# A change to a kernel

A Trainium2 kernel in raw Bass. Each change is traced through the code before it is run; then its result is given, and at the end why.

## The inputs

From the reference program:

~~~python
D_MODEL = 1024
BATCH = 1
SEQ = 256
DEPTH = 2
CTX_LEN = 256
GRID_W = 64
N_MOD = 6
RMS_EPS = 1e-6
NEG_INF = -1e30
D_POOL = D_MODEL // 2
POOL_WINDOWS = (2, 4, 8, 16)
D_POOL_GROUP = D_POOL // len(POOL_WINDOWS)
NA_HEAD_DIM = 64
D_NA = D_MODEL - D_POOL
NA_HEADS = D_NA // NA_HEAD_DIM
WIN_R = 8
WIN_C = 16
D_IN_EVEN = D_POOL + 3 * D_NA
RW_HEAD = 64
RW_HEADS = D_MODEL // RW_HEAD
DECAY_LORA = 64
AAA_LORA = 64
GATE_LORA = 128
GN_EPS = 64e-5
D_FF = 4 * D_MODEL
HEAD_DIM = 64
ROPE_DIM = HEAD_DIM // 4
ROPE_THETA = 500000.0
NORM_EPS = 1e-6
NEG_INF_2 = -1e30
FORCE_SCORE = 1e6
MOBA_HEADS = D_MODEL // (2 * HEAD_DIM)
MOBA_BLOCK = 256
MOBA_TOPK = 3
MOBA_QCHUNK = 32
DIFF_HEADS = D_MODEL // (4 * HEAD_DIM)
DIFF_VDIM = 2 * HEAD_DIM
DIFF_QCHUNK = 128
MOBA_W = MOBA_HEADS * HEAD_DIM
DIFF_QK_W = DIFF_HEADS * 2 * HEAD_DIM
DIFF_V_W = DIFF_HEADS * DIFF_VDIM
EVEN_IN = 3 * MOBA_W + 2 * DIFF_QK_W + DIFF_V_W
EVEN_MIX = MOBA_W + DIFF_V_W
NSA_GROUP = 4
CMP_BLOCK = 32
def setup_inputs(seed=0):
    out = dict(first_inputs(seed))
    for name, value in second_inputs(seed + 1).items():
        if name != "x":
            out[name + "_2"] = value
    return out
def setup_inputs(seed=0):
    import zlib
    import numpy as np
    out = dict(_drawn_inputs(seed))
    spreads = {}
    factors = {'ev_rpb': 8.0,
     'rw_w1': 8.0,
     'rw_w2': 8.0,
     'rw_a0': 3.521,
     'rw_a1': 4.479,
     'rw_a2': 4.112,
     'rw_kk': 3.099,
     'rw_lnb': 8.0,
     'norm1_g_2': 8.0,
     'norm2_g_2': 4.039,
     'final_g_2': 2.894,
     'ev_lambda_2': 8.0,
     'ev_subln_g_2': 8.0,
     'od_cmp_pos_2': 6.59,
     'od_cmp_b1_2': 8.0,
     'od_cmp_b2_2': 8.0,
     'moe_bg_2': 8.0,
     'moe_be_2': 8.0}
    for name, (base, spread) in spreads.items():
        noise = np.random.default_rng([zlib.crc32(name.encode()), seed]).standard_normal(out[name].shape)
        drawn = base * np.exp(spread * noise) if base else spread * noise
        out[name] = jnp.asarray(drawn.astype(out[name].dtype))
    for name, factor in factors.items():
        out[name] = (out[name] * factor).astype(out[name].dtype)
    return out
~~~

## The kernel

This version passes the check below. Parts that the changes do not touch are left out, as marked.

~~~python
import numpy as np
import concourse.bass as bass
from concourse import mybir
from contextlib import ExitStack
FP32 = mybir.dt.float32
FP32R = mybir.dt.float32r
INT32 = mybir.dt.int32
ALU = mybir.AluOpType
ACT = mybir.ActivationFunctionType
AX = mybir.AxisListType
P = 128
D = 1024
KT = D // P
SEQ = 256
CTX, X = 0, 1
HD = 64
# ... lines 17 to 22 left out
PAIRS = KT
# ... lines 24 to 68 left out
        for lv in range(1, LEVELS):
# ... lines 70 to 155 left out
    taken = dict.fromkeys(g, 0)
# ... lines 157 to 223 left out
        self.own = (None, 0)
        self.counter = None
        self.at_block = 0
        self.taken = {}
# ... lines 228 to 231 left out
    def step(self, *event, by=1, sem=None):
        s = sem or self.counter
        self.count[s] = self.count.get(s, 0) + by
        self.own = (s, self.count[s])
        if event:
            self.mark(*event)
        return self.semaphore(s), by
    def mark(self, *event):
        assert event not in self.events.at, event
        self.events.at[event] = self.own
    def wait_ge(self, name, value):
        if name is not None and self.reached.get(name, 0) < value:
            self.reached[name] = value
            self.eng.wait_ge(self.semaphore(name), value)
def bass_two_blocks(nc, weights, consts, params, small, bias, pool_inv, x_t, out_t, events):
    ctx = ExitStack()
    with ctx:
# ... lines 249 to 253 left out
        def after(*event):
            if not events.known:
                return None, 0
            return events.known[event]
# ... lines 258 to 264 left out
        ps = ctx.enter_context(nc.psum_tensor("banks", [P, 8, 512], FP32))
        def cn(name, a=0, w=None, rows=slice(0, P)):
            at, width = CONST_COLS[name]
            return CN[rows, at + a:at + (a + w if w else width)]
        def pr(name, a=0, w=None, rows=slice(0, P)):
            at, width = PARAM_COLS[name]
            return PR[rows, at + a:at + (a + w if w else width)]
        def area(at, *dims):
            n = int(np.prod(dims))
            assert at + n <= ARENA, (at, dims)
            v = arena[:, at:at + n]
            if len(dims) == 1:
                return v
            names = "abcd"[:len(dims)]
            return v.rearrange(f"p ({' '.join(names)}) -> p {' '.join(names)}", **dict(zip(names, dims)))
        def psum(bank, a=0, w=512, rows=slice(0, P)):
            return ps[rows, bank, a:a + w]
# ... lines 282 to 287 left out
        SMALL = ARENA - 6144
# ... lines 289 to 338 left out
        def take_bank(pe, key, banks=None):
            pool = banks or bank_state["open"]
            b = pool[bank_state["next"] % len(pool)]
            bank_state["next"] += 1
            if bank_state["holder"][b] is not None:
                pe.wait_ge(*after("taken", *bank_state["holder"][b]))
            bank_state["holder"][b] = key
            events.where[key] = b
            return b
        def bank_of(key):
            return events.where_known.get(key, 0)
# ... lines 350 to 545 left out
        def load_table(act, fn):
            act.wait_ge(*after("consts"))
            act.wait_ge(*act.own)
            nc.scalar.activation(TOUCH[:, 0:1], cn("eps", 0, 1), fn).then_inc(*act.step())
# ... lines 550 to 651 left out
        def scaled_vector(v, key, m, half, seg, x=XT):
# ... lines 653 to 693 left out
        def normed_residual_vector(v, key, m, half, seg, x=XT):
# ... lines 695 to 796 left out
                        ins = nc.tensor.transpose(psum(b, i * P, P, slice(0, w)), S[:, u % 3, col:col + w], cn("ident"))
# ... lines 798 to 819 left out
        def att_vector(v, A, between={}):
# ... lines 821 to 845 left out
            def weights(u):
# ... lines 847 to 850 left out
                nc.vector.reciprocal(M[:, u % 3, 9:9 + k], M[:, u % 3, 6:6 + k]).then_inc(*v.step())
# ... lines 852 to 856 left out
                if A.subtract:
# ... lines 858 to 860 left out
                    nc.vector.scalar_tensor_tensor(s[:, c0:c0 + w], s[:, c1:c1 + w], M[:, u % 3, 10:11],
                                                   s[:, c0:c0 + w], ALU.mult, ALU.add).then_inc(*v.step())
# ... lines 863 to 874 left out
        def att_scalar(act, A):
# ... lines 876 to 885 left out
            def turned(u):
# ... lines 887 to 889 left out
                for n in range(0, len(blocks), 4):
# ... lines 891 to 897 left out
                    for i, m, w in runs:
                        nc.scalar.activation(T[0:w, u % 2, (n + i) * P:(n + i + m) * P],
                                             psum(b, i * P, m * P, slice(0, w)), ACT.Copy).then_inc(*act.step())
                    act.mark("taken", A.name, "turned", u, n // 4)
                act.mark(A.name, "T", u)
            def out(u):
                act.wait_ge(*after(A.name, "out", u))
                rows, _ = A.values(u)
                nc.scalar.activation(A.place(u), psum(bank_of((A.name, "out", u)), 0, P, rows), ACT.Copy).then_inc(*act.step("taken", A.name, "out", u))
# ... lines 907 to 927 left out
        def half(h):
            return slice(HD * (h % 2), HD * (h % 2) + HD)
# ... lines 930 to 950 left out
        def load_low_rank(g):
# ... lines 952 to 957 left out
            g.eng.dma_start(LOW["g2"], small[:, 5120:6144]).then_inc(*g.step("gate_w2", by=16, sem="gate_w2_loaded"))
            g.wait_ge(*after("read", KT - 1))
            g.eng.dma_start(SORT, small[:, 6656:6656 + N_SORT]).then_inc(*g.step("sorting", by=16, sem="sorting_loaded"))
        def pool_pool(g):
# ... lines 962 to 965 left out
            for gi in range(4):
                u = UP[:, gi]
                src, shifts = u, []
                for lv in range(gi + 1):
# ... lines 970 to 973 left out
                    nc.gpsimd.tensor_tensor(dst[:, :, lo:hi], src[:, :, lo + up:hi + up],
                                            src[:, :, lo - down:hi - down], ALU.add).then_inc(*g.step())
# ... lines 976 to 989 left out
        def pool_scalar(act):
            act.stage("pooling")
            for gi in range(4):
                act.wait_ge(*after("pool", gi))
                b = bank_of(("pool", gi))
                nc.scalar.activation(CAT[:, :, gi, :], psum(b).rearrange("p (s t) -> p s t", t=SEQ), ACT.Copy,
                                     scale=pr("pool_scale", gi, 1)).then_inc(*act.step("taken", "pool", gi))
# ... lines 997 to 1028 left out
        def ev_in_scalar(act):
            act.stage("project_ev_in")
            act.wait_ge(*after("pads"))
            for n in range(8):
                EV_IN.high(act, n + EV_IN.ahead)
                if n < 6:
                    for g in (2 * n, 2 * n + 1):
                        act.wait_ge(*after("ev_in", g))
                        nc.scalar.activation(ev_place(g), psum(bank_of(("ev_in", g))).rearrange("p (s t) -> p s t", t=SEQ),
                                             ACT.Copy).then_inc(*act.step("taken", "ev_in", g))
                else:
                    for seg in range(2):
                        act.wait_ge(*after("ev_v", n - 6, seg))
                        nc.scalar.activation(VA[:, 2 * seg:2 * seg + 2, (n - 6) * 256:(n - 5) * 256],
                                             psum(bank_of(("ev_v", n - 6, seg))).rearrange("p (t c) -> p t c", c=256),
                                             ACT.Copy).then_inc(*act.step("taken", "ev_v", n - 6, seg))
# ... lines 1045 to 1129 left out
        def mlp0_scalar(act):
            act.stage("mlp0")
            for n in range(32):
                q, r = divmod(n, 8)
                MLP0.high(act, n + MLP0.ahead)
                if r < 4:
# ... lines 1136 to 1141 left out
                    for f in tiles:
                        act.wait_ge(*after("taken", "x02_up", f))
                        nc.scalar.activation(H8[:, f % 8], H8[:, f % 8], ACT.Square).then_inc(*act.step("squared", f))
                    for f in tiles:
                        act.wait_ge(*after("squared", f))
                        nc.scalar.activation(H8_HI[:, f % 8], H8[:, f % 8], ACT.Copy).then_inc(*act.step("quarter_high", f))
                elif q == 0:
                    for g in (2 * r - 8, 2 * r - 7):
                        act.wait_ge(*after("x02_part", q, g))
                        nc.scalar.activation(YT[:, :, g, :], two(psum(bank_of(("x02_part", q, g)))), ACT.Copy).then_inc(*act.step("taken", "x02_part", q, g))
                elif q == 3:
                    for g in (2 * r - 8, 2 * r - 7):
                        act.wait_ge(*after("taken", "x02_part", q, g))
                        nc.scalar.activation(squares_of("y_x02", BOTH, g), YT[:, :, g, :], ACT.Square).then_inc(
                            *act.step("square", "y_x02", CTX, g))
        def two(x):
            return x.rearrange("p (s t) -> p s t", t=SEQ)
        def mlp0_vector(v):
            v.stage("mlp0")
            for n in range(32):
# ... lines 1162 to 1167 left out
                elif q:
                    for g in (2 * r - 8, 2 * r - 7):
# ... lines 1170 to 1172 left out
                        nc.vector.tensor_tensor(y, y, two(psum(bank_of(("x02_part", q, g)))), ALU.add).then_inc(*v.step("taken", "x02_part", q, g))
# ... lines 1174 to 1206 left out
        def mlp_split_scalar(act):
            act.stage("mlp_up")
            for i in range(16):
# ... lines 1210 to 1213 left out
                for f in (2 * i, 2 * i + 1):
# ... lines 1215 to 1217 left out
                    nc.scalar.activation(RELU2[:, f % 3], RELU[:, f % 3], ACT.Square).then_inc(*act.step("relu2", f))
                for f in (2 * i, 2 * i + 1):
                    act.wait_ge(*after("relu2", f))
                    nc.scalar.activation(HID_HI[:, f], RELU2[:, f % 3], ACT.Copy).then_inc(*act.step("hidden_high", f))
            act.stage("mlp_down")
            def y_tile(g):
                act.wait_ge(*after("x12_down", g))
                src = psum(bank_of(("x12_down", g)), 0, SEQ)
                nc.scalar.activation(squares_of("y_x12", ONE, g), src, ACT.Square).then_inc(
                    *act.step("square", "y_x12", X, g))
                nc.scalar.activation(YT[:, X, g, :], src, ACT.Copy).then_inc(*act.step("taken", "x12_down", g))
# ... lines 1229 to 1248 left out
        RR = area(0, KT, SEQ)
        XX = area(8192, 2, KT, SEQ)
        MIX = [area(12288, 2, KT, SEQ), area(16896, 2, KT, SEQ)]
        KK = area(16896, KT, 512)
        KR = area(20992, KT, 512)
        VP = area(25088, 8, PAIRS, HD)
        HW, HA = area(29184, 8, 2, CHUNK), area(SMALL + 5120, 8, 2, CHUNK)
        GH = area(16384, SEQ)
        LOW = {n: area(SMALL + 1024 * i, D) for i, n in enumerate(("w1", "a1", "g1", "w2", "a2", "g2"))}
# ... lines 1258 to 1260 left out
        def mixes_vector(v):
            v.stage("mixes")
            def shifted(seg):
                v.wait_ge(*after("h", "n1_1", KT - 1, seg))
                H, S = HT[:, seg], XX[:, seg]
                nc.vector.tensor_tensor(S[:, :, 1:255], H[:, :, 0:254], H[:, :, 2:256], ALU.add).then_inc(*v.step())
# ... lines 1267 to 1272 left out
            for i, (n, mu, segs) in enumerate(MIX_ORDER):
# ... lines 1274 to 1276 left out
                for k in range(KT):
                    nc.vector.scalar_tensor_tensor(MIX[i % 2][:, sg, k, :], XX[:, sg, k, :],
                                                   pr("mu", mu * KT + k, 1), HT[:, sg, k, :], ALU.mult, ALU.add).then_inc(*v.step("mix", n, k))
# ... lines 1280 to 1308 left out
        def rwv_out(q, share, copy, then):
            for jj in range(4):
# ... lines 1311 to 1314 left out
                for late in range(2):
                    src = psum(b, 0, 512, half(late)).rearrange("p (t a o i) -> p t a o i", t=2, o=2, i=HD)
                    dst = VP[:, 4 * seg:4 * seg + 4].rearrange("p (t c) a i -> p t c a i", c=2)[:, :, late, 2 * jj:2 * jj + 2]
# ... lines 1318 to 1321 left out
                    q.mark("wv_out", share)
                q.stage("removal_key")
                then(jj)
        def root_of(t):
# ... lines 1326 to 1335 stand in the diff
            def context_sums(g):
                if g == 3:
                    x_sums_tensor(pe, "n1_1", [CTX])
                    pe.stage("project_wr")
            project_tensor(pe, "wr", "wr", lambda k: MIX[0][:, X, k, :], lambda k: [("mix", "r", k)], [X], "project_wr",
# ... lines 1341 to 1354 left out
            def kk_sums():
                b = take_bank(pe, ("kk_sum",), [6])
                for t in range(KT):
                    pe.wait_ge(*after("kk_squares", t))
                    ins = nc.tensor.matmul(psum(b, 0, 512, slice(0, 16)), head_rows(t), root_of(t), start=(t == 0),
                                           stop=(t == KT - 1))
                ins.then_inc(*pe.step("kk_sum"))
            def kk_spread(tiles):
# ... lines 1363 to 1369 stand in the diff
                j = next_block(pe, "wv")
                for seg in range(2):
                    if (jj, seg) == (3, 1):
                        wkv_tensor(pe, 1)
                        pe.stage("project_wv")
                    b = take_bank(pe, ("wv", jj, seg), range(6))
                    for t in range(2):
                        for k in range(KT):
                            ins = nc.tensor.matmul(psum(b, t * SEQ, SEQ), MIX[0][:, seg, k, t * P:(t + 1) * P],
# ... lines 1379 to 1390 left out
        def features_scalar(act):
            def squares(tiles):
                for t in tiles:
                    act.wait_ge(*after("wk_out", t))
                    nc.scalar.activation(root_of(t), KR[:, t], ACT.Square, scale=pr("kk", t, 1)).then_inc(*act.step("kk_squares", t))
# ... lines 1396 to 1412 left out
            def after_block(jj):
                if jj == 0:
                    act.wait_ge(*after("low_g"))
                    nc.scalar.activation(GH, psum(bank_of(("low_g",)), 0, SEQ), ACT.Sigmoid).then_inc(*act.step("taken", "low_g"))
                    load_table(act, ACT.Sqrt)
                    act.wait_ge(*after("taken", "kk_sum"))
                    nc.scalar.activation(HEAD_ROOT, HEAD_ROOT, ACT.Sqrt).then_inc(*act.step("kk_root"))
                elif jj == 1:
                    wkv_scalar(act, first=True)
            rwv_out(act, 0, act_copy, after_block)
        HEAD_ROOT = area(30208, 512)[0:16]
        SPREAD = area(31232, D)[0:16]
        def kk_root_vector(v):
# ... lines 1426 to 1432 stand in the diff
            v.wait_ge(*after("low_g"))
            v.wait_ge(*v.own)
            for t in tiles:
                v.wait_ge(*after("kk_spread", t))
                nc.vector.scalar_tensor_tensor(KK[:, t], KR[:, t], pr("kk", t, 1), psum(bank_of(("kk_spread", t))),
# ... lines 1438 to 1440 left out
        WK = {}
# ... lines 1442 to 1447 left out
        for n in ("E", "A", "L", "BN", "C", "S"):
            WK[n] = area(at, 2, PAIRS, 64)
# ... lines 1450 to 1452 left out
        def slots_area(at, *dims):
            n = int(np.prod(dims))
            assert at + n <= N_SLOTS * SLOT
            return ring[:, at:at + n].rearrange("p (a b c) -> p a b c", a=dims[0], b=dims[1], c=dims[2])
# ... lines 1457 to 1462 stand in the diff
                return c
            return 3 - c if c < 4 else 11 - c
        def flat(v):
            return v.rearrange("p a b -> p (a b)")
        def bank3(key, w=64):
            return psum(bank_of(key)).rearrange("p (a b) -> p a b", b=w)
        def pairs_matmul(pe, key, terms, width=64, pairs=range(PAIRS), ready=()):
            b = take_bank(pe, key, WORK_BANKS)
# ... lines 1471 to 1486 left out
                    ins = nc.tensor.transpose(psum(b, n * P, P, slice(0, 64)), src[:, 4 * part + n, :], cn("ident"))
                ins.then_inc(*pe.step(*key, part))
        def turned_out(act, key, dst):
            for part in range(2):
                act.wait_ge(*after(*key, part))
                src = psum(bank_of(key + (part,)), 0, 512, slice(0, 64)).rearrange("p (a h i) -> p a h i", h=2, i=64)
                for h in range(2):
                    nc.scalar.activation(dst[half(h), 4 * part:4 * part + 4, :], src[:, :, h, :], ACT.Copy).then_inc(
# ... lines 1495 to 1498 left out
        def wkv_tensor(pe, part):
# ... lines 1500 to 1517 left out
            def seed(c, d):
# ... lines 1519 to 1524 left out
                nc.tensor.matmul(psum(b), cn("ident"), flat(WK["XI"][:, d]), start=True, stop=True).then_inc(
                    *pe.step("seed", c, d))
            def grow(c, d, lv):
                b, XI, Z = INVERSE_BANKS[d], WK["XI"][:, d], WK["Z"][:, d]
                pe.wait_ge(*after("z_out", c, d, lv))
                pe.wait_ge(*after("inverse_t", c, d, lv - 1))
                for p in range(PAIRS):
                    for h in range(2):
                        r = half(h)
# ... lines 1534 to 1539 stand in the diff
            if part == 1:
                for d in range(2):
                    orders("bm", 0, d, WK["B"][:, d], "beta")
                for d in range(2):
                    orders("gm", 0, d, WK["G"][:, d], "gamma")
                raws(1)
                return
            for c in range(8):
                main = c >= 4
                for lv in range(1, LEVELS):
# ... lines 1550 to 1558 left out
                    if lv in (1, 4):
                        d = 0 if lv == 1 else 1
                        AR, GM, S, cc = AR_OF[c % 2][:, d], WK["GM"][:, d], WK["S"][:, d], place_of(c, d)
                        pairs_matmul(pe, ("w", c, d),
                                     lambda p, r: ([(AR[r, p, 0:64], S[r, p, :])] if c else [])
# ... lines 1564 to 1577 stand in the diff
                    if c < 7:
                        pairs_matmul(pe, ("s", c, d),
                                     lambda p, r: [(BN[r, p, :], U[r, p, :]), (GN[r, p, :], VP[r, cc, p, :])],
                                     ready=[("u_out", c, d), ("bn_out", c, d), ("gn_out", c, d)])
                    if main:
                        pairs_matmul(pe, ("y", c, d), lambda p, r: [(S[r, p, :], AR[r, p, 64:128]),
                                                                    (U[r, p, :], BM[r, p, 64:128]),
                                                                    (VP[r, cc, p, :], GM[r, p, 64:128])],
# ... lines 1586 to 1593 left out
        def wkv_scalar(act, first):
# ... lines 1595 to 1601 left out
            def decays(c, d):
                E, L, C = (WK[n][:, d] for n in ("E", "L", "C"))
# ... lines 1604 to 1608 left out
                if c >= 4:
                    act.wait_ge(*act.own)
                    nc.scalar.activation(flat(C), flat(C), ACT.Exp, scale=-DECAY).then_inc(*act.step("decay", c, d))
            def system_out(n, dst, c, d):
# ... lines 1613 to 1618 stand in the diff
                    *act.step("inverse_t", c, d, lv))
            if first:
                sigmoids(0)
                load_table(act, ACT.Exp)
# ... lines 1623 to 1625 left out
            for c in range(8):
                ahead = c < 7
                for lv in range(1, LEVELS):
                    if lv == 3 and ahead:
                        load_table(act, ACT.Exp)
                    if lv == 1 and ahead:
                        sigmoids(c + 1)
                    for d in range(2):
# ... lines 1634 to 1639 stand in the diff
                        act.mark("bn_out", c, d)
                        turned_out(act, ("gn", c, d), WK["GN"][:, d])
# ... lines 1642 to 1649 stand in the diff
            tt, stt = nc.vector.tensor_tensor, nc.vector.scalar_tensor_tensor
            def over_steps(name, d=0):
                return pr(name, d * KT, KT).unsqueeze(2).to_broadcast([P, PAIRS, 64])
            def tokens(c, d):
                return slice(place_of(c, d) * CHUNK, place_of(c, d) * CHUNK + CHUNK)
            def x_tokens(c, d):
                return slice(tokens(c, d).start - SEQ, tokens(c, d).stop - SEQ)
            def raw_in(c):
                for n, buf, bias_name in (("w", WK["L"], "w0"), ("a", WK["A"], "a0")):
                    bias_ = pr(bias_name).rearrange("p (d a) -> p a d", d=2)
                    for part in range(2):
                        own = slice(4 * part, 4 * part + 4)
                        v.wait_ge(*after(n + "_raw", c, part))
                        tt(buf[:, :, own, :].rearrange("p d a i -> p a d i"),
                           psum(bank_of((n + "_raw", c, part))).rearrange("p (a d i) -> p a d i", d=2, i=CHUNK),
                           bias_[:, own, :].unsqueeze(3).to_broadcast([P, 4, 2, CHUNK]), add).then_inc(
                               *v.step("taken", n + "_raw", c, part))
                    v.mark(n + "_in", c)
            def running(c, d):
                E, L, C = (WK[n][:, d] for n in ("E", "L", "C"))
                v.wait_ge(*after("w_in_sig", c, d))
                nc.vector.tensor_tensor_scan(flat(C), cn("scan_keep"), flat(L), 0.0, mul, add).then_inc(*v.step())
# ... lines 1672 to 1674 left out
                else:
                    tt(E, C[:, :, 63:64].to_broadcast([P, PAIRS, 64]), C, sub).then_inc(*v.step())
                    v.wait_ge(*v.own)
                    tt(C, E, L, add).then_inc(*v.step())
                v.mark("running", c, d)
            def erased(c, d):
# ... lines 1681 to 1683 left out
                tt(AR[:, :, 0:64], kk, E, mul).then_inc(*v.step("alpha", c, d))
# ... lines 1685 to 1689 left out
                tt(E, kk, L, mul).then_inc(*v.step())
                v.wait_ge(*v.own)
                stt(flat(B), flat(E), -1.0, flat(A), mul, mul).then_inc(*v.step("beta", c, d))
            def written(c, d):
# ... lines 1694 to 1696 left out
                if main:
                    v.wait_ge(*after("decay", c, d))
                    tt(AR[:, :, 64:128], RR[:, :, x_tokens(c, d)], C, mul).then_inc(*v.step())
                v.mark("rho", c, d)
                v.wait_ge(*v.own)
                stt(E, A, 1.0, over_steps("ka"), sub, mul).then_inc(*v.step())
                v.wait_ge(*v.own)
                stt(E, E, 1.0, k, add, mul).then_inc(*v.step())
# ... lines 1705 to 1707 left out
                if main:
# ... lines 1709 to 1711 left out
                    else:
                        tt(ks, ks, E, add).then_inc(*v.step())
                tt(G, E, L, mul).then_inc(*v.step("gamma", c, d))
            def state(c, d):
# ... lines 1716 to 1718 left out
                if main:
# ... lines 1720 to 1723 left out
                        nc.vector.tensor_copy(ys, src).then_inc(*v.step("taken", "y", c, d))
                    else:
                        tt(ys, ys, src, add).then_inc(*v.step("taken", "y", c, d))
# ... lines 1727 to 1730 left out
                if c:
                    tt(S, S, bank3(("s", c, d)), add).then_inc(*v.step("taken", "s", c, d))
                    v.wait_ge(*v.own)
                    tt(S, S, end, mul).then_inc(*v.step("state", c, d))
                else:
                    tt(S, bank3(("s", c, d)), end, mul).then_inc(*v.step("taken", "s", c, d))
                    v.mark("state", c, d)
            def masked(name, c, d, dst):
                w = 128 if c >= 4 else 64
                for i, pairs in enumerate(order_parts(c)):
# ... lines 1741 to 1744 left out
                    tt(dst[:, pairs[0]:pairs[0] + n, 0:w], src, mask, mul).then_inc(*v.step("taken", name, c, d, i))
                v.mark(name + "_out", c, d)
            def first_inverse(c, d):
                XI, bm = WK["XI"][:, d], WK["BM"][:, d]
                I = cn("ident64").unsqueeze(1).to_broadcast([P, PAIRS, 64])
                first = cn("first_level", 64 * (1 - d), 64).unsqueeze(1).to_broadcast([P, PAIRS, 64])
# ... lines 1751 to 1753 left out
                tt(XI, bm[:, :, 0:64], first, mul).then_inc(*v.step())
                v.wait_ge(*v.own)
                tt(XI, XI, I, add).then_inc(*v.step("inverse_t", c, d, 0))
                v.wait_ge(*v.own)
                nc.vector.transpose(flat(WK["X"][:, d]), flat(XI)).then_inc(*v.step("inverse", c, d, 0))
# ... lines 1759 to 1764 stand in the diff
                    first_inverse(c, d)
                for d in range(2):
                    masked("gm", c, d, WK["GM"][:, d])
                if c < 7:
# ... lines 1769 to 1779 left out
            for c in range(8):
                ahead = c < 7
                for lv in range(1, LEVELS):
                    for d in range(2):
                        mask = cn("later_levels", (d * 5 + lv - 1) * 64, 64).unsqueeze(1).to_broadcast([P, PAIRS, 64])
                        v.wait_ge(*after("z", c, d, lv))
                        tt(WK["Z"][:, d], bank3(("z", c, d, lv)), mask, mul).then_inc(*v.step("taken", "z", c, d, lv))
                        v.mark("z_out", c, d, lv)
                    if ahead and lv == 2:
# ... lines 1789 to 1797 stand in the diff
                        erased(c + 1, 0)
                    if ahead and lv == 4:
# ... lines 1800 to 1805 stand in the diff
                    state(c, d)
# ... lines 1807 to 1893 stand in the diff
            b = take_bank(pe, (key + "_rot", g))
            pe.wait_ge(*after(*ready))
            nc.tensor.matmul(psum(b, 0, SEQ), cn("swap"), raw, start=True, stop=True).then_inc(*pe.step(key + "_rot", g))
        def rope_pool(g_, key, g, raw, dst, ready):
            g_.wait_ge(*after(*ready))
            nc.gpsimd.tensor_tensor(dst, raw, cn("cos"), ALU.mult).then_inc(*g_.step(key + "_cos", g))
        def rope_vector(v, key, g, raw, dst):
            v.wait_ge(*after(key + "_rot", g))
            v.wait_ge(*after(key + "_cos", g))
            nc.vector.tensor_tensor(raw, psum(bank_of((key + "_rot", g)), 0, SEQ), cn("sin"), ALU.mult).then_inc(*v.step("taken", key + "_rot", g))
            v.wait_ge(*v.own)
            nc.vector.tensor_tensor(dst, dst, raw, ALU.add).then_inc(*v.step(key + "_roped", g))
# ... lines 1906 to 1932 left out
        def ev2_scalar(act):
            act.stage("project_ev2")
            for i, (kind, n) in enumerate(E2_BLOCKS):
                EV2.high(act, i + EV2.ahead)
                if kind == "t":
                    for g in (2 * n, 2 * n + 1):
                        act.wait_ge(*after("e2", g))
                        nc.scalar.activation(RAW[:, g], psum(bank_of(("e2", g)), 0, SEQ), ACT.Copy).then_inc(*act.step("taken", "e2", g))
# ... lines 1941 to 1943 left out
                "p (a b) -> p a b", b=256), ACT.Copy).then_inc(*act.step("taken", "e2v", n))
# ... lines 1945 to 1950 left out
        def lambda_tensor(pe):
            b = take_bank(pe, ("lambda_sums",))
            pe.wait_ge(*after("lambda_products"))
            nc.tensor.matmul(psum(b, 0, 2), cn("ones"), LF[:, 0:2], start=True, stop=True).then_inc(*pe.step("lambda_sums"))
        def ev2_vector(v):
# ... lines 1956 to 1969 left out
            nc.vector.tensor_scalar(LF[:, 9:10], LF[:, 6:7], -LAMBDA_INIT, None, ALU.add).then_inc(*v.step("lambda"))
# ... lines 1971 to 2020 left out
        def subln_tensor(pe):
            pe.stage("head_norm")
            for h in range(4):
                b = take_bank(pe, ("head_sum", h))
                pe.wait_ge(*after("head_square", h))
                nc.tensor.matmul(psum(b, 0, SEQ), cn("ones"), RAW[:, h], start=True, stop=True).then_inc(*pe.step("head_sum", h))
        def subln_scalar(act):
            act.stage("head_norm")
            act.wait_ge(*act.own)
            for h in range(4):
                nc.scalar.activation(RAW[:, h], OB[:, h], ACT.Square).then_inc(*act.step("head_square", h))
            load_table(act, ACT.Sqrt)
            for h in range(4):
                act.wait_ge(*after("head_sum", h))
                nc.scalar.activation(RAW[:, 4 + h], psum(bank_of(("head_sum", h)), 0, SEQ), ACT.Sqrt,
                                     bias=cn("eps", 0, 1), scale=1.0 / P).then_inc(*act.step("taken", "head_sum", h))
        def subln_vector(v, h):
            if h == 0:
                nc.vector.tensor_scalar(LF[:, 10:11], pr("subln"), 1.0 - LAMBDA_INIT, None, ALU.mult).then_inc(*v.step())
            v.wait_ge(*after("taken", "head_sum", h))
            nc.vector.reciprocal(RAW[:, 4 + h], RAW[:, 4 + h]).then_inc(*v.step())
# ... lines 2042 to 2088 left out
        def moe_tensor(pe, l):
# ... lines 2090 to 2098 left out
                    ins = nc.tensor.transpose(psum(turned[n], (k % 4) * P, P), tile, cn("ident"))
# ... lines 2100 to 2115 left out
            nc.tensor.matmul(psum(b, 0, 4), sort_const("earlier"), G[:, 0], start=True, stop=True)
            nc.tensor.matmul(psum(b, 4, 4), sort_const("earlier"), G[:, 1], start=True, stop=False)
            nc.tensor.matmul(psum(b, 4, 4), cn("ones"), G[:, 0], start=False, stop=True)
            nc.tensor.matmul(psum(b, 8, 4), cn("ones"), G[:, 0], start=True, stop=False)
            nc.tensor.matmul(psum(b, 8, 4), cn("ones"), G[:, 1], start=False, stop=True).then_inc(*pe.step("counts", l))
# ... lines 2121 to 2168 left out
                    ins = nc.tensor.transpose(psum(b, h * P, P), AE[:, u % 3, h * P:(h + 1) * P], cn("ident"))
# ... lines 2170 to 2235 left out
        def moe_vector(v, l):
# ... lines 2237 to 2240 left out
            def step(ins):
                ins.then_inc(*v.step())
                v.wait_ge(*v.own)
            bias_ = pr("router_b", l * 20, 20)
            for t in range(2):
                v.wait_ge(*after("route", l, t))
                tt(R["logits"][:, t], psum(bank_of(("route", l, t)), 0, 20), bias_, ALU.add).then_inc(
# ... lines 2248 to 2264 left out
            step(nc.vector.tensor_reduce(R["own"], R["big"].rearrange("p t g e -> p t e g"), AX.X, ALU.add))
# ... lines 2266 to 2278 left out
            tt(R["at"], psum(b, 0, 8).rearrange("p (a b) -> p a b", b=4),
               R["starts"][:, 0:4].unsqueeze(1).to_broadcast([P, 2, 4]), ALU.add).then_inc(*v.step("taken", "counts", l))
# ... lines 2281 to 2323 left out
            tt(R["first"], R["first"], R["second"], ALU.add).then_inc(*v.step("token_weights", l))
# ... lines 2325 to 2363 left out
        def expert_residual_vector(v, l):
# ... lines 2365 to 2367 left out
            for k in range(KT):
                v.wait_ge(*after("moe_y", l, k | 1))
                nc.vector.scalar_tensor_tensor(XT[:, X, k, :], psum(k // 2, (k % 2) * SEQ, SEQ), mod_col(m, 5, k, X),
                                               XT[:, X, k, :], ALU.mult, ALU.add).then_inc(*v.step("x", f"moe{l}", X, k))
# ... lines 2372 to 2876 left out
~~~

## The check

Each version is built for the chip and then run in the instruction-level simulator with its race detector on. The run must end, and the outputs must be finite and agree with the reference within bounds. A version can fail by a data race, a semaphore race, a deadlock, NaN or inf, wrong values, a read of memory that it has not written, or a refusal by the build. The simulator fills memory that was never written with NaN and refuses most reads of bytes that still belong to an earlier tile.

## Change 1, to the kernel above

~~~diff
--- before.py
+++ after.py
@@ -1326,10 +1326,10 @@
             return area(30208 + 512 * t, 512)
         def head_rows(t):
             return cn("heads", 14 - 2 * t, 16)
-        def head_columns(t):
-            return SPREAD[:, t * P:(t + 1) * P]
-        def spread_vector(v):
-            nc.vector.tensor_copy(SPREAD.rearrange("p (a b) -> p a b", b=HD),
+        def head_columns(t, spread):
+            return spread[:, t * P:(t + 1) * P]
+        def spread_vector(v, spread):
+            nc.vector.tensor_copy(spread.rearrange("p (a b) -> p a b", b=HD),
                                   cn("ident", 0, 16, slice(0, 16)).unsqueeze(2).to_broadcast([16, 16, HD])).then_inc(*v.step())
         def features_tensor(pe):
             mv = lambda i, segs: (lambda k: MIX[i % 2][:, seg_of(segs), k, :])
@@ -1363,7 +1363,7 @@
                 for t in tiles:
                     b = take_bank(pe, ("kk_spread", t), range(6))
                     pe.wait_ge(*after("kk_inverse"))
-                    nc.tensor.matmul(psum(b), head_columns(t), HEAD_ROOT, start=True, stop=True).then_inc(
+                    nc.tensor.matmul(psum(b), head_columns(t, SPREAD), HEAD_ROOT, start=True, stop=True).then_inc(
                         *pe.step("kk_spread", t))
             pe.wait_ge(*after("mix", "v", KT - 1))
             for jj in range(4):
@@ -1426,7 +1426,7 @@
             v.wait_ge(*after("kk_sum"))
             nc.vector.tensor_scalar(HEAD_ROOT, psum(bank_of(("kk_sum",)), 0, 512, slice(0, 16)), 1e-24, None, ALU.max).then_inc(
                 *v.step("taken", "kk_sum"))
-            spread_vector(v)
+            spread_vector(v, SPREAD)
             v.wait_ge(*after("kk_root"))
             nc.vector.reciprocal(HEAD_ROOT, HEAD_ROOT).then_inc(*v.step("kk_inverse"))
         def removal_key_vector(v, tiles):
@@ -1457,6 +1457,10 @@
         for i, n in enumerate(("X", "XI", "Z", "U", "GN")):
             WK[n] = slots_area(1024 * i, 2, PAIRS, 64)
         AR_OF = [WK["AR"], slots_area(5120, 2, PAIRS, 128)]
+        VT, GATE = KK[:, :, SEQ:], KR[:, :, SEQ:]
+        RKS, YL = area(30208, KT, SEQ), area(32256, KT, SEQ)
+        YSQ = area(4096, KT, SEQ)
+        Y_ROOT, Y_SPREAD, CENTRE = area(6144, SEQ)[0:16], area(6400, D)[0:16], area(7424, P)
         WORK_BANKS, INVERSE_BANKS = [0, 1, 2, 3, 4], [5, 6]
         def place_of(c, d):
             if d == 0:
@@ -1534,6 +1538,30 @@
                         ins = nc.tensor.matmul(psum(b, p * 64, 64, r), Z[r, p, :], XI[r, p, :], start=False,
                                                stop=True, skip_group_check=True)
                 ins.then_inc(*pe.step("grown", c, d, lv))
+            def value_turned(part):
+                b = take_bank(pe, ("vt", part), WORK_BANKS)
+                I = cn("ident64")
+                for n in range(2):
+                    p = 2 * part + n
+                    for c in range(4):
+                        for h in range(2):
+                            ins = nc.tensor.matmul(psum(b, n * SEQ + c * 64, 64, half(h)), VP[half(h), 4 + c, p, :],
+                                                   I[half(h), :], start=True, stop=True)
+                ins.then_inc(*pe.step("vt", part))
+            def bonus(part):
+                b = take_bank(pe, ("bonus", part), WORK_BANKS)
+                pe.wait_ge(*after("rks", 2 * part + 1))
+                for n in range(2):
+                    ins = nc.tensor.matmul(psum(b, n * SEQ, SEQ), cn("block_ones"), RKS[:, 2 * part + n], start=True, stop=True)
+                ins.then_inc(*pe.step("bonus", part))
+            def gate(part):
+                b = take_bank(pe, ("gate", part), WORK_BANKS)
+                pe.wait_ge(*after("taken", "low_g"))
+                pe.wait_ge(*after("gate_w2"))
+                for n in range(2):
+                    t = 2 * part + n
+                    ins = nc.tensor.matmul(psum(b, n * SEQ, SEQ), LOW["g2"][:, t * P:(t + 1) * P], GH, start=True, stop=True)
+                ins.then_inc(*pe.step("gate", part))
             if part == 0:
                 raws(0)
                 return
@@ -1564,14 +1592,23 @@
                                      + [(GM[r, p, 0:64], VP[r, cc, p, :])],
                                      ready=[("gm_out", c, d), ("wv_out", 0), ("wv_out", 1)]
                                      + ([("state", c - 1, d)] if c else []))
+                    if lv < 5 and c == 7:
+                        value_turned(lv - 1)
+                        bonus(lv - 1)
                     if lv in (2, 3) and c < 7:
                         d = lv - 2
                         pairs_turned(pe, ("bn", c, d), WK["B"][:, d])
                         pairs_turned(pe, ("gn", c, d), WK["G"][:, d])
+                if c == 7:
+                    gate(0)
+                    gate(1)
                 for d in range(2):
                     XI, W = WK["XI"][:, d], WK["U"][:, d]
                     pairs_matmul(pe, ("u", c, d), lambda p, r: [(XI[r, p, :], W[r, p, :])],
                                  ready=[("w_out", c, d), ("inverse_t", c, d, LEVELS - 1)])
+                if c == 7:
+                    gate(2)
+                    gate(3)
                 for d in range(2):
                     AR, BM, GM, S, U = AR_OF[c % 2][:, d], WK["BM"][:, d], WK["GM"][:, d], WK["S"][:, d], WK["Z"][:, d]
                     BN, GN, cc = WK["BN"][:, d], WK["GN"][:, d], place_of(c, d)
@@ -1613,6 +1650,11 @@
                 act.wait_ge(*after(n, c, d))
                 nc.scalar.activation(WK[dst][:, d], bank3((n, c, d)), ACT.Copy).then_inc(*act.step("taken", n, c, d))
                 act.mark(n + "_out", c, d)
+            def gate_out(part):
+                act.wait_ge(*after("gate", part))
+                act.wait_ge(*after("gamma", 7, 1))
+                nc.scalar.activation(GATE[:, 2 * part:2 * part + 2], psum(bank_of(("gate", part))).rearrange(
+                    "p (a b) -> p a b", b=SEQ), ACT.Copy).then_inc(*act.step("taken", "gate", part))
             def inverse_out(c, d, lv):
                 act.wait_ge(*(after("inverse", c, d, lv) if lv < LEVELS - 1 else after("grown", c, d, lv)))
                 nc.scalar.activation(flat(WK["XI"][:, d]), psum(INVERSE_BANKS[d]), ACT.Copy).then_inc(
@@ -1634,6 +1676,14 @@
                         inverse_out(c, d, lv)
                     if lv in (1, 4):
                         system_out("w", "U", c, 0 if lv == 1 else 1)
+                    if lv == 1 and not ahead:
+                        load_table(act, ACT.Sqrt)
+                    if lv < 5 and not ahead:
+                        part = lv - 1
+                        act.wait_ge(*after("vt", part))
+                        act.wait_ge(*after("beta", 7, 1))
+                        nc.scalar.activation(VT[:, 2 * part:2 * part + 2], psum(bank_of(("vt", part))).rearrange(
+                            "p (a b) -> p a b", b=SEQ), ACT.Copy).then_inc(*act.step("taken", "vt", part))
                     if lv in (2, 3) and ahead:
                         d = lv - 2
                         turned_out(act, ("bn", c, d), WK["BN"][:, d])
@@ -1642,8 +1692,14 @@
                         act.mark("gn_out", c, d)
                     if lv in (2, 3) and ahead:
                         decays(c + 1, lv - 2)
+                if not ahead:
+                    for part in range(2):
+                        gate_out(part)
                 for d in range(2):
                     system_out("u", "Z", c, d)
+                if not ahead:
+                    for part in range(2, 4):
+                        gate_out(part)
         def wkv_vector(v, part):
             v.stage("recurrence")
             mul, add, sub = ALU.mult, ALU.add, ALU.subtract
@@ -1759,6 +1815,12 @@
             def turned(c, d, lv):
                 v.wait_ge(*after("grown", c, d, lv))
                 nc.vector.transpose(flat(WK["X"][:, d]), psum(INVERSE_BANKS[d])).then_inc(*v.step("inverse", c, d, lv))
+            def value_bonus(part):
+                v.wait_ge(*after("bonus", part))
+                v.wait_ge(*after("taken", "vt", part))
+                two = VT[:, 2 * part:2 * part + 2]
+                tt(two, psum(bank_of(("bonus", part))).rearrange("p (a b) -> p a b", b=SEQ), two, mul).then_inc(
+                    *v.step("taken", "bonus", part))
             def orders_out(c):
                 for d in range(2):
                     masked("bm", c, d, WK["BM"][:, d])
@@ -1789,9 +1851,14 @@
                         running(c + 1, 1)
                     if ahead and lv == 4:
                         written(c + 1, 0)
+                    if lv < 5 and not ahead:
+                        for t in (2 * lv - 2, 2 * lv - 1):
+                            stt(RKS[:, t], RR[:, t], pr("rk", t, 1), WK["KS"][:, t], mul, mul).then_inc(*v.step("rks", t))
                     if lv < LEVELS - 1:
                         for d in range(2):
                             turned(c, d, lv)
+                    if lv > 1 and not ahead:
+                        value_bonus(lv - 2)
                     if ahead and lv == 1:
                         running(c + 1, 0)
                     if ahead and lv == 3:
@@ -1800,6 +1867,12 @@
                         erased(c + 1, 1)
                     if ahead and lv == 5:
                         written(c + 1, 1)
+                if not ahead:
+                    spread_vector(v, Y_SPREAD)
+                    stt(CENTRE, cn("block_ones"), -1.0 / HD, cn("ident"), mul, add).then_inc(*v.step("centre"))
+                    for t in range(KT):
+                        v.wait_ge(*after("taken", "gate", t // 2))
+                        stt(VT[:, t], VT[:, t], pr("lnb", t, 1), GATE[:, t], add, mul).then_inc(*v.step())
                 for d in range(2):
                     v.wait_ge(*after("inverse_t", c, d, LEVELS - 1))
                     v.mark("taken", "inverse_sum", c, d)
@@ -1807,87 +1880,56 @@
                 if ahead:
                     orders_out(c + 1)
             v.mark("recurrence_done")
-        VT = area(16896, KT, SEQ)
-        YC = area(18944, KT, SEQ)
-        Q1 = area(8192, KT, SEQ)
-        Q2 = area(10240, KT, SEQ)
-        RD = area(4096, KT, SEQ)
         def readout_tensor(pe):
             pe.stage("readout")
-            I = cn("ident64")
+            pe.wait_ge(*after("recurrence_done"))
             for part in range(4):
-                b = take_bank(pe, ("vt", part))
-                pe.wait_ge(*after("recurrence_done"))
+                b = take_bank(pe, ("yc", part), range(6))
                 for n in range(2):
-                    p = 2 * part + n
-                    for c in range(4):
-                        for h in range(2):
-                            ins = nc.tensor.matmul(psum(b, n * SEQ + c * 64, 64, half(h)), VP[half(h), 4 + c, p, :],
-                                                   I[half(h), :], start=True, stop=True)
-                ins.then_inc(*pe.step("vt", part))
-            for t in range(KT):
-                b = take_bank(pe, ("y_mean", t), range(6))
-                nc.tensor.matmul(psum(b, 0, SEQ), cn("block_ones"), WK["Y"][:, t], start=True, stop=True).then_inc(*pe.step("y_mean", t))
+                    ins = nc.tensor.matmul(psum(b, n * SEQ, SEQ), CENTRE, WK["Y"][:, 2 * part + n], start=True, stop=True)
+                ins.then_inc(*pe.step("yc", part))
             b = take_bank(pe, ("y_var",), [6])
             for t in range(KT):
-                pe.wait_ge(*after("yc_square", t))
-                ins = nc.tensor.matmul(psum(b, 0, SEQ, slice(0, 16)), head_rows(t), Q1[:, t], start=(t == 0),
+                pe.wait_ge(*after("yc_square", t // 2))
+                ins = nc.tensor.matmul(psum(b, 0, SEQ, slice(0, 16)), head_rows(t), YSQ[:, t], start=(t == 0),
                                        stop=(t == KT - 1))
             ins.then_inc(*pe.step("y_var"))
-            for t in range(KT):
-                b = take_bank(pe, ("bonus", t), range(6))
-                pe.wait_ge(*after("rks", t))
-                nc.tensor.matmul(psum(b, 0, SEQ), cn("block_ones"), Q2[:, t], start=True, stop=True).then_inc(*pe.step("bonus", t))
-            for t in range(KT):
-                b = take_bank(pe, ("y_spread", t), range(6))
+            for part in range(4):
+                b = take_bank(pe, ("y_spread", part), range(6))
                 pe.wait_ge(*after("y_inverse"))
-                nc.tensor.matmul(psum(b, 0, SEQ), head_columns(t), RD[0:16, 0], start=True, stop=True).then_inc(
-                    *pe.step("y_spread", t))
-                b = take_bank(pe, ("gate", t), range(6))
-                pe.wait_ge(*after("taken", "low_g"))
-                pe.wait_ge(*after("gate_w2"))
-                nc.tensor.matmul(psum(b, 0, SEQ), LOW["g2"][:, t * P:(t + 1) * P], GH, start=True, stop=True).then_inc(*pe.step("gate", t))
+                for n in range(2):
+                    ins = nc.tensor.matmul(psum(b, n * SEQ, SEQ), head_columns(2 * part + n, Y_SPREAD), Y_ROOT,
+                                           start=True, stop=True)
+                ins.then_inc(*pe.step("y_spread", part))
         def readout_scalar(act):
             act.stage("readout")
             for part in range(4):
-                act.wait_ge(*after("vt", part))
-                nc.scalar.activation(VT[:, 2 * part:2 * part + 2], psum(bank_of(("vt", part))).rearrange(
-            "p (a b) -> p a b", b=SEQ), ACT.Copy).then_inc(*act.step("taken", "vt", part))
-            for t in range(KT):
-                act.wait_ge(*after("yc", t))
-                nc.scalar.activation(Q1[:, t], YC[:, t], ACT.Square).then_inc(*act.step("yc_square", t))
-            load_table(act, ACT.Sqrt)
+                act.wait_ge(*after("yc", part))
+                nc.scalar.activation(YSQ[:, 2 * part:2 * part + 2], psum(bank_of(("yc", part))).rearrange(
+                    "p (a b) -> p a b", b=SEQ), ACT.Square).then_inc(*act.step("yc_square", part))
             act.wait_ge(*after("y_var"))
-            nc.scalar.activation(RD[0:16, 0], psum(bank_of(("y_var",)), 0, SEQ, slice(0, 16)), ACT.Sqrt,
+            nc.scalar.activation(Y_ROOT, psum(bank_of(("y_var",)), 0, SEQ, slice(0, 16)), ACT.Sqrt,
                                  bias=cn("eps", 1, 1, slice(0, 16)), scale=1.0 / HD).then_inc(*act.step("taken", "y_var"))
         def readout_vector(v):
             v.stage("readout")
             stt, tt = nc.vector.scalar_tensor_tensor, nc.vector.tensor_tensor
-            v.wait_ge(*v.own)
             for t in range(KT):
-                v.wait_ge(*after("y_mean", t))
-                stt(YC[:, t], psum(bank_of(("y_mean", t)), 0, SEQ), -1.0 / HD, WK["Y"][:, t], ALU.mult, ALU.add).then_inc(*v.step("taken", "y_mean", t))
-                v.mark("yc", t)
-            v.wait_ge(*after("y_mean", KT - 1))
-            for t in range(KT):
-                stt(Q2[:, t], RR[:, t], pr("rk", t, 1), WK["KS"][:, t], ALU.mult, ALU.mult).then_inc(*v.step("rks", t))
-            v.wait_ge(*after("taken", "vt", 3))
-            for t in range(KT):
-                v.wait_ge(*after("bonus", t))
-                tt(VT[:, t], psum(bank_of(("bonus", t)), 0, SEQ), VT[:, t], ALU.mult).then_inc(*v.step("taken", "bonus", t))
-            spread_vector(v)
+                v.wait_ge(*after("yc_square", t // 2))
+                stt(YL[:, t], psum(bank_of(("yc", t // 2)), (t % 2) * SEQ, SEQ), pr("lng", t, 1), GATE[:, t],
+                    ALU.mult, ALU.mult).then_inc(*v.step())
+                if t % 2:
+                    v.mark("taken", "yc", t // 2)
             v.wait_ge(*after("taken", "y_var"))
-            nc.vector.reciprocal(RD[0:16, 0], RD[0:16, 0]).then_inc(*v.step("y_inverse"))
-            for t in range(KT):
-                v.wait_ge(*after("y_spread", t))
-                stt(YC[:, t], YC[:, t], pr("lng", t, 1), psum(bank_of(("y_spread", t)), 0, SEQ), ALU.mult, ALU.mult).then_inc(
-                    *v.step("taken", "y_spread", t))
+            nc.vector.reciprocal(Y_ROOT, Y_ROOT).then_inc(*v.step("y_inverse"))
+            for part in range(4):
+                two = slice(2 * part, 2 * part + 2)
+                v.wait_ge(*after("y_spread", part))
+                tt(YL[:, two], YL[:, two], psum(bank_of(("y_spread", part))).rearrange("p (a b) -> p a b", b=SEQ),
+                   ALU.mult).then_inc(*v.step("taken", "y_spread", part))
                 v.wait_ge(*v.own)
-                stt(YC[:, t], YC[:, t], pr("lnb", t, 1), VT[:, t], ALU.add, ALU.add).then_inc(*v.step())
-                v.wait_ge(*v.own)
-                v.wait_ge(*after("gate", t))
-                tt(MIX[0][:, X, t, :], YC[:, t], psum(bank_of(("gate", t)), 0, SEQ), ALU.mult).then_inc(*v.step("taken", "gate", t))
-                v.mark("read", t)
+                tt(MIX[0][:, X, two, :], YL[:, two], VT[:, two], ALU.add).then_inc(*v.step())
+                for t in (2 * part, 2 * part + 1):
+                    v.mark("read", t)
         CAT2 = area(12288, KT, SEQ)
         B2 = 31100
         def rope_tensor(pe, key, raw, g, ready):
~~~

### Trace

**Step 1, the hunks in order.**
- `head_columns` and `spread_vector` take the spread buffer as an argument. The key-norm path passes `SPREAD`.
- New views: `VT`/`GATE` are columns 256..511 of `KK`/`KR`. `RKS` is 30208..32256, `YL` 32256..34304, `YSQ` 4096..6144, `Y_ROOT` 6144..6400, `Y_SPREAD` 6400..7424, `CENTRE` 7424..7552.
- PE: `value_turned`, `bonus` and `gate` run inside chunk 7 on `WORK_BANKS`.
- ACT: `gate_out`, the `vt` copies and an early Sqrt table load.
- Vector: `rks`, `value_bonus`, `Y_SPREAD`, `CENTRE` and the folding of gate into `VT`.
- Readout: four `yc` banks, `y_var` on bank 6, four `y_spread` banks. `y_mean` and the late bonus, vt and gate work go.

**Step 2, arithmetic.** The old result was (yc·lng·inv + lnb + bonus·v)·gate. The new one forms `YL` = yc·lng·gate and `VT` = (bonus·v + lnb)·gate, multiplies `YL` by inv and adds. These are equal. `CENTRE` = block_ones·(−1/64) + ident, a symmetric matrix, so `lhsT.T` is harmless and the product is y minus its head mean. The variance keeps `scale=1.0 / HD` and the same eps column.

**Step 3, shapes.** `VT[:, 2 * part:2 * part + 2]` is [128,2,256], strided by 512, and the bank view is [128,2,256]. `Y_SPREAD` rearranged is [16,16,64], as before. The spread matmul has K = 16, M = 128, N = 256 in each half bank. Each Vector instruction takes one PSUM tensor at most, and outputs are fp32.

**Step 4, are KK and KR dead when overwritten?** KK's last recurrence reads are in `erased(7,1)`: `alpha`, then `tt(E, kk, L, mul)`, then `beta`. ACT waits `after("beta", 7, 1)`, whose count lies behind those reads. KR is read in `written(7,1)` before `G`, and `gate_out` waits `("gamma", 7, 1)`. Both come in chunk 6's trip, so the waits are satisfiable. `value_turned` only reads the upper half of VP, never moves it.

**Step 5, rks and bonus indices.** At lv = 1 Vector writes t = 0, 1 and PE `bonus(0)` waits `("rks", 1)`. At lv = 3 it writes 4, 5 and PE waits 5. At lv = 4 it writes 6, 7 and PE waits 7. With `LEVELS` = 6 (five masks per direction), `value_bonus(lv - 2)` runs for lv 2..5, parts 0..3. Vector issues `rks` before `turned`, and PE grows before it waits for `rks`, so neither holds the other. KS chunk 7 precedes gamma; Vector has since waited for gm products that depended on gamma.

**Step 6, can bank rotation close a cycle?** Relative to chunk 7's first take: z,z,w,vt0,b0 take 0..4; z,z,vt1,b1 take 0..3; z(3,0) takes 4, held by b0. Vector releases b0 at lv 2 after `turned(2)`, before it needs z(3,0). Then z(3,1) takes 0, vt2 1, b2 2, z(4,0) 3 (b1, released at lv 3), z(4,1) 4, w1 0, vt3 1, b3 2. The last waits for b2, released at lv 4 after `turned(4)`, whose grown result PE has already produced. z(5) takes 3 and 4; gate0 0 (w1), gate1 1 (vt3), u0 2 (b3, released at lv 5), u1 3, gate2 4, gate3 0 (gate0), y0 1, y1 2. ACT evacuates gates 0, 1, then u0, u1, then gates 2, 3, the same order as PE. Every wait points backwards.

**Step 7, same-engine read after write on VT.** The Trainium skill's Vector page says the DRAIN does not make this safe. Between `value_bonus(3)` and `stt(VT[:, t], ...)` there is no own wait. The path is: u0 waits for `("taken", "bonus", 3)` through its bank, PE issues gate3 later, ACT copies it, and Vector waits `("taken", "gate", 3)` for t = 6, 7. Parts 0, 1 and 2 are covered by z(3,0), z(4,0) and b3 taking their banks. This chain closes the hazard by bank rotation.

**Step 8, the gate's inputs.** PE waits for taken `low_g` and `gate_w2`. LOW["g2"] shares SMALL+5120 with HA. The load's own waits are left out; if they named the end of the recurrence, this would hang. The last HA read is chunk 7's raw products, consumed in chunk 6's preparation, so nothing printed forces such a wait.

**Step 9, new buffers against live WK tensors.** Addresses of WK are left out. RKS overwrites 30208..32256 from lv = 1 to lv = 4; if that held BM, y(7) would be spoilt. A 2048-wide AR there is dead, since chunk 7 uses `AR_OF[1]` in the ring and state(6) has awaited y(6). For 4096..7552, E, A, L and BN are dead in chunk 7: s(7) is skipped, and `written(7,1)` finished E, A and L. S is not dead, as y(7) reads it. The old readout used `RD` at 4096 only after the recurrence, so it does not settle the placement. Both sizes match dead tensors, but the addresses stay unseen.

**Step 10, activation tables.** `load_table(act, ACT.Sqrt)` at lv = 1 of chunk 7 is followed in the recurrence and the readout only by Copy, Square and Sqrt. Sigmoids and decays are guarded by `ahead`. Square already runs in `subln_scalar` before its Sqrt load, and the skill lists square among the cheap functions, with cheap ones as filler in every set.

**Step 11, readout ordering.** `recurrence_done` carries Vector's last count, past `Y_SPREAD`, `CENTRE`, `VT` and the final Y. ACT squares a yc bank; Vector reads it only after `("yc_square", t // 2)`, so the two readers do not collide, and `taken yc` follows both. `y_var` waits for `yc_square`; Sqrt writes `Y_ROOT`, and the reciprocal waits `taken y_var`. `y_spread` waits `y_inverse`, which is later than every `YL` write on Vector, so the in-place product is ordered. The final add has an own wait before it. Bank 6 waits for its inverse holder, marked taken before `recurrence_done`. Events `yc`, `gate` and `bonus` are each marked once per part.

**Step 12, forecast.** No printed line gives a fault. The riskiest new accesses are the early writes to `RKS` and `Y_SPREAD`, whose safety rests on addresses not printed. The VT fold is closed by `v.wait_ge(*after("taken", "gate", t // 2))`. The forecast is a pass, with leftover risk in aliasing and the hidden `gate_w2` wait.

Verdict before the run: it passes the check (chance of passing: 77 in 100).

### Result

The version passed the check. It also gave the right result on a Trainium2 chip.

## Why change 1 passed

A near version failed with a data race:

~~~text
PsumBankConflict: PSUM bank conflict (core 0): Activation READ(banks) and the earlier DVE READ(banks) both use PSUM bank 3, partitions 0-31, and nothing orders them: the earlier instruction is DVE instruction #1808 and engine Activation is only synchronized with DVE instructions through #1806.
[cut]
~~~

From that version to this one:

~~~diff
--- before.py
+++ after.py
@@ -1915,5 +1915,5 @@
             stt, tt = nc.vector.scalar_tensor_tensor, nc.vector.tensor_tensor
             for t in range(KT):
-                v.wait_ge(*after("yc", t // 2))
+                v.wait_ge(*after("yc_square", t // 2))
                 stt(YL[:, t], psum(bank_of(("yc", t // 2)), (t % 2) * SEQ, SEQ), pr("lng", t, 1), GATE[:, t],
                     ALU.mult, ALU.mult).then_inc(*v.step())
~~~

The easiest place to break is the new readout, where two engines read each `yc` bank: ACT squares `psum(bank_of(("yc", part)))` and Vector multiplies the same bank by `lng` and the gate. PE's `yc` event orders both after the matmul but not against each other. In the passing version Vector executes `v.wait_ge(*after("yc_square", t // 2))`, so its read starts after ACT's has completed.

The near version waited on `("yc", t // 2)` there. Its message names Activation READ against an earlier DVE READ on PSUM bank 3, partitions 0-31, with Activation synchronized with DVE only through #1806 while the earlier read is #1808. The message does not print the two instructions, but the only line that differs puts the `stt` into `YL` behind the `ACT.Square` of the same bank, and with it the run passes. The deciding rule, in the message and on the Trainium skill's PSUM page, is that two engines, even two readers, need an order on one bank and quadrant.

The remaining new work also keeps order: `VT` and `GATE` wait for `beta` and `gamma` of chunk 7, and the bonus product waits for `("taken", "vt", part)`.

The trace in hindsight. The forecast was right. Step 11 decided it: it saw both readers of a `yc` bank and quoted `("yc_square", t // 2)`, the one line in which the near version differs.

Step 9 is false in "Both sizes match dead tensors": `RKS` is 2048 wide, the size it gives AR, but 4096..7552 is 3456 wide, against 1024 for each of E, A, L and BN; it would only fit inside their 4096. Step 10 misstates the skill page on ScalarE: its filler list names relu, copy, identity and abs, not square, which stands in the 1 ULP row of its precision table, so the page does not say that the Sqrt set holds Square.

Steps 6 and 7 rest on the z products rotating through `WORK_BANKS`, which is in left-out lines; steps 8 and 9 rest on the hidden `gate_w2` waits and WK addresses. The pass settles these for the simulator, and the right chip result agrees. Step 12 ranked aliasing above the bank read that really broke.

To carry over. When a change lets ScalarE and VectorE both read one matmul result straight from PSUM, check that one reader waits for the other's completion; a wait by each on the matmul alone leaves a bank conflict.
